# Start order of the first four matmul tiles after a split layer norm, PSUM staging of layer-norm squares, and an early activation-table switch

A Trainium2 kernel in raw Bass, reviewed for correctness before it was run.

## The reference

~~~python
import jax, jax.numpy as jnp
from jax import lax
import numpy as np
D_MODEL = 1024
BATCH = 1
SEQ = 512
DEPTH = 2
CHUNK = 64
CONV_W = 4
BR_W = 512
N_BRANCH = 3
DN_HEADS = 4
DN_DK = 128
DN_DV = 128
LRU_W = BR_W
LRU_BLOCKS = 8
LRU_BLK = LRU_W // LRU_BLOCKS
LRU_C = 8.0
LA_HEADS = 8
LA_HD = 64
LA_PAST = 8
LA_BAND = (LA_PAST + 1) * CHUNK
REL_CLIP = 128
MEM_LEN = 256
XA_HEADS = 4
XA_HD = D_MODEL // XA_HEADS
D_FF = 2816
ALPHA = (2 * DEPTH) ** 0.25
BETA = (8 * DEPTH) ** -0.25
LN_EPS = 1e-5
NORM_EPS = 1e-6
NEG_INF = -1e30
SPLITS = (DN_HEADS * DN_DK, DN_HEADS * DN_DK, DN_HEADS * DN_DV, DN_HEADS * DN_DV,
          DN_HEADS, DN_HEADS, LRU_W, LRU_W, LA_HEADS * LA_HD, LA_HEADS * LA_HD,
          LA_HEADS * LA_HD, N_BRANCH * D_MODEL)
N_IN = sum(SPLITS)
kernel_name = "hybrid_deltanet_rglru_chunkattn_deepnorm"
def layer_norm(x, g, b):
    xf = x.astype(jnp.float32)
    mu = xf.mean(-1, keepdims=True)
    var = jnp.square(xf - mu).mean(-1, keepdims=True)
    return ((xf - mu) * lax.rsqrt(var + LN_EPS) * g.astype(jnp.float32)
            + b.astype(jnp.float32)).astype(x.dtype)
def swiglu(x, w12, w3):
    g, u = jnp.split(x @ w12, 2, axis=-1)
    return (jax.nn.silu(g) * u) @ w3
def causal_dwconv(x, w):
    c = x.shape[-1]
    return lax.conv_general_dilated(
        x, w[:, None, :].astype(x.dtype), window_strides=(1,),
        padding=[(CONV_W - 1, 0)], dimension_numbers=('NWC', 'WIO', 'NWC'),
        feature_group_count=c)
def l2norm(t):
    return t * lax.rsqrt(jnp.sum(t * t, axis=-1, keepdims=True) + NORM_EPS)
def chunk_gated_delta(q, k, v, g, beta):
    b_, s_, h, dk = q.shape
    dv = v.shape[-1]
    n = s_ // CHUNK
    def chunks(t):
        t = t.reshape((b_, n, CHUNK, h) + t.shape[3:])
        return jnp.moveaxis(t, (1, 3), (0, 2))
    qc, kc, vc = chunks(q), chunks(k), chunks(v)
    G = jnp.cumsum(chunks(g), axis=-1)
    bc = chunks(beta)
    idx = jnp.arange(CHUNK)
    causal = idx[:, None] >= idx[None, :]
    decay = jnp.exp(jnp.where(causal, G[..., :, None] - G[..., None, :], -jnp.inf))
    kb = kc * bc[..., None]
    m = jnp.einsum('nbhid,nbhjd->nbhij', kb, kc) * decay
    m = jnp.where(idx[:, None] > idx[None, :], m, 0.0) + jnp.eye(CHUNK, dtype=m.dtype)
    rhs = jnp.concatenate([vc * bc[..., None], kb * jnp.exp(G)[..., None]], axis=-1)
    sol = lax.linalg.triangular_solve(m, rhs, left_side=True, lower=True,
                                      unit_diagonal=True)
    u, w = sol[..., :dv], sol[..., dv:]
    qk = jnp.einsum('nbhid,nbhjd->nbhij', qc, kc) * decay
    q_dec = qc * jnp.exp(G)[..., None]
    k_dec = kc * jnp.exp(G[..., -1:] - G)[..., None]
    g_last = jnp.exp(G[..., -1])
    def step(state, inp):
        qd, kd, u_i, w_i, qk_i, gl = inp
        v_new = u_i - jnp.einsum('bhck,bhkv->bhcv', w_i, state)
        o = (jnp.einsum('bhck,bhkv->bhcv', qd, state)
             + jnp.einsum('bhij,bhjv->bhiv', qk_i, v_new))
        state = state * gl[..., None, None] + jnp.einsum('bhck,bhcv->bhkv', kd, v_new)
        return state, o
    state0 = jnp.zeros((b_, h, dk, dv), jnp.float32)
    _, o = lax.scan(step, state0, (q_dec, k_dec, u, w, qk, g_last))
    return jnp.moveaxis(o, (0, 2), (1, 3)).reshape(b_, s_, h, dv)
def gated_deltanet(q, k, v, z, b, a, conv_w, a_log, dt_bias, norm_w):
    f32 = jnp.float32
    b_, s_ = q.shape[:2]
    qkv = jax.nn.silu(causal_dwconv(jnp.concatenate([q, k, v], axis=-1), conv_w))
    q, k, v = jnp.split(qkv.astype(f32), [DN_HEADS * DN_DK, 2 * DN_HEADS * DN_DK], axis=-1)
    q = l2norm(q.reshape(b_, s_, DN_HEADS, DN_DK)) * (DN_DK ** -0.5)
    k = l2norm(k.reshape(b_, s_, DN_HEADS, DN_DK))
    v = v.reshape(b_, s_, DN_HEADS, DN_DV)
    beta = jax.nn.sigmoid(b.astype(f32))
    g = -jnp.exp(a_log.astype(f32)) * jax.nn.softplus(a.astype(f32) + dt_bias.astype(f32))
    o = chunk_gated_delta(q, k, v, g, beta)
    zf = z.reshape(b_, s_, DN_HEADS, DN_DV).astype(f32)
    o = (o * lax.rsqrt(jnp.mean(o * o, axis=-1, keepdims=True) + NORM_EPS)
         * norm_w.astype(f32) * jax.nn.silu(zf))
    return o.reshape(b_, s_, DN_HEADS * DN_DV).astype(z.dtype)
def _lin_combine(e1, e2):
    a1, b1 = e1
    a2, b2 = e2
    return a1 * a2, a2 * b1 + b2
def rglru_branch(xb, gate_in, conv_w, conv_b, gate_w, gate_b, lam):
    f32 = jnp.float32
    b_, s_ = xb.shape[:2]
    xc = (causal_dwconv(xb, conv_w) + conv_b).astype(f32)
    blk = xc.reshape(b_, s_, LRU_BLOCKS, LRU_BLK)
    gates = jnp.einsum('bsnd,gnde->gbsne', blk, gate_w.astype(f32))
    gates = gates.reshape(2, b_, s_, LRU_W) + gate_b.astype(f32)[:, None, None, :]
    r = jax.nn.sigmoid(gates[0])
    i = jax.nn.sigmoid(gates[1])
    log_a = -LRU_C * r * jax.nn.softplus(-lam.astype(f32))
    a = jnp.exp(log_a)
    u = xc * i * jnp.sqrt(-jnp.expm1(2.0 * log_a))
    _, h = lax.associative_scan(_lin_combine, (a, u), axis=1)
    return (h * jax.nn.gelu(gate_in.astype(f32))).astype(xb.dtype)
def chunk_band_attention(q, k, v, rel_table):
    b_, s_ = q.shape[:2]
    n = s_ // CHUNK
    shp = (b_, n, CHUNK, LA_HEADS, LA_HD)
    q, k, v = q.reshape(shp), k.reshape(shp), v.reshape(shp)
    pad = ((0, 0), (LA_PAST, 0), (0, 0), (0, 0), (0, 0))
    kp, vp = jnp.pad(k, pad), jnp.pad(v, pad)
    kb = jnp.concatenate([kp[:, w:w + n] for w in range(LA_PAST + 1)], axis=2)
    vb = jnp.concatenate([vp[:, w:w + n] for w in range(LA_PAST + 1)], axis=2)
    s = jnp.einsum('bnqhd,bnkhd->bhnqk', q, kb,
                   preferred_element_type=jnp.float32) * (LA_HD ** -0.5)
    qi = jnp.arange(CHUNK)[:, None]
    kj = jnp.arange(LA_BAND)[None, :]
    rel = kj - LA_PAST * CHUNK - qi
    bias = rel_table.astype(jnp.float32)[:, jnp.clip(rel, -REL_CLIP, REL_CLIP) + REL_CLIP]
    valid = (jnp.arange(n)[:, None] - LA_PAST + kj // CHUNK) >= 0
    s = jnp.where(valid[None, None, :, None, :], s + bias[None, :, None], NEG_INF)
    p = jax.nn.softmax(s, axis=-1).astype(v.dtype)
    o = jnp.einsum('bhnqk,bnkhd->bnqhd', p, vb)
    return o.reshape(b_, s_, LA_HEADS * LA_HD)
def hybrid_mixer(x, w_in, dn_conv_w, dn_a_log, dn_dt_bias, dn_norm_w, lru_conv_w,
                 lru_conv_b, lru_gate_w, lru_gate_b, lru_lambda, la_rel_bias,
                 w_branch, w_out):
    b_, s_ = x.shape[:2]
    proj = x @ w_in
    (dq, dk, dv, dz, db, da, lx, lg, aq, ak, av, gl) = jnp.split(
        proj, np.cumsum(SPLITS)[:-1].tolist(), axis=-1)
    ya = gated_deltanet(dq, dk, dv, dz, db, da, dn_conv_w, dn_a_log, dn_dt_bias, dn_norm_w)
    yb = rglru_branch(lx, lg, lru_conv_w, lru_conv_b, lru_gate_w, lru_gate_b, lru_lambda)
    yc = chunk_band_attention(aq, ak, av, la_rel_bias)
    up = jnp.einsum('bsrc,rcd->bsrd', jnp.stack([ya, yb, yc], axis=2), w_branch)
    gates = jax.nn.sigmoid(gl.astype(jnp.float32)).reshape(b_, s_, N_BRANCH, D_MODEL)
    merged = jnp.sum(gates.astype(x.dtype) * up, axis=2)
    return merged @ w_out
def memory_cross_attention(x, mem, wq, wkv, wo):
    b_, s_ = x.shape[:2]
    q = (x @ wq).reshape(b_, s_, XA_HEADS, XA_HD)
    k, v = jnp.split(mem @ wkv, 2, axis=-1)
    k = k.reshape(b_, MEM_LEN, XA_HEADS, XA_HD)
    v = v.reshape(b_, MEM_LEN, XA_HEADS, XA_HD)
    s = jnp.einsum('bshd,bmhd->bhsm', q, k,
                   preferred_element_type=jnp.float32) * (XA_HD ** -0.5)
    p = jax.nn.softmax(s, axis=-1).astype(v.dtype)
    o = jnp.einsum('bhsm,bmhd->bshd', p, v).reshape(b_, s_, D_MODEL)
    return o @ wo
def setup_inputs(seed: int = 0) -> dict:
    key = jax.random.key(seed)
    ks = jax.random.split(key, 24)
    f32 = jnp.float32
    def nrm(k, shape, fan_in, scale=1.0):
        return jax.random.normal(k, shape, f32) * (scale * fan_in ** -0.5)
    x = jax.random.normal(ks[0], (BATCH, SEQ, D_MODEL), f32)
    mem = jax.random.normal(ks[1], (BATCH, MEM_LEN, D_MODEL), f32)
    ln_g = 1.0 + 0.02 * jax.random.normal(ks[2], (DEPTH, 4, D_MODEL), f32)
    ln_b = 0.02 * jax.random.normal(ks[3], (DEPTH, 4, D_MODEL), f32)
    ffn_w12 = nrm(ks[4], (DEPTH, 2, D_MODEL, 2 * D_FF), D_MODEL)
    ffn_w3 = nrm(ks[5], (DEPTH, 2, D_FF, D_MODEL), D_FF, BETA)
    mix_w_in = nrm(ks[6], (DEPTH, D_MODEL, N_IN), D_MODEL)
    dn_conv_w = nrm(ks[7], (DEPTH, CONV_W, 2 * DN_HEADS * DN_DK + DN_HEADS * DN_DV), CONV_W)
    dn_a_log = jnp.log(jax.random.uniform(ks[8], (DEPTH, DN_HEADS), f32, 1.0, 16.0))
    dt = jnp.exp(jax.random.uniform(ks[9], (DEPTH, DN_HEADS), f32,
                                    float(np.log(1e-3)), float(np.log(1e-1))))
    dn_dt_bias = dt + jnp.log(-jnp.expm1(-dt))
    dn_norm_w = 1.0 + 0.02 * jax.random.normal(ks[10], (DEPTH, DN_DV), f32)
    lru_conv_w = nrm(ks[11], (DEPTH, CONV_W, LRU_W), CONV_W)
    lru_conv_b = 0.01 * jax.random.normal(ks[12], (DEPTH, LRU_W), f32)
    lru_gate_w = nrm(ks[13], (DEPTH, 2, LRU_BLOCKS, LRU_BLK, LRU_BLK), LRU_BLK)
    lru_gate_b = 0.01 * jax.random.normal(ks[14], (DEPTH, 2, LRU_W), f32)
    a_c = jax.random.uniform(ks[15], (DEPTH, LRU_W), f32, 0.9, 0.999)
    a0 = a_c ** (1.0 / LRU_C)
    lru_lambda = jnp.log(a0) - jnp.log1p(-a0)
    la_rel_bias = 0.1 * jax.random.normal(ks[16], (DEPTH, LA_HEADS, 2 * REL_CLIP + 1), f32)
    w_branch = nrm(ks[17], (DEPTH, N_BRANCH, BR_W, D_MODEL), BR_W)
    mix_w_out = nrm(ks[18], (DEPTH, D_MODEL, D_MODEL), D_MODEL, BETA)
    xa_wq = nrm(ks[19], (DEPTH, D_MODEL, D_MODEL), D_MODEL)
    xa_wkv = nrm(ks[20], (DEPTH, D_MODEL, 2 * D_MODEL), D_MODEL)
    xa_wo = nrm(ks[21], (DEPTH, D_MODEL, D_MODEL), D_MODEL, BETA)
    return {"x": x, "mem": mem, "ln_g": ln_g, "ln_b": ln_b, "ffn_w12": ffn_w12,
            "ffn_w3": ffn_w3, "mix_w_in": mix_w_in, "dn_conv_w": dn_conv_w,
            "dn_a_log": dn_a_log, "dn_dt_bias": dn_dt_bias, "dn_norm_w": dn_norm_w,
            "lru_conv_w": lru_conv_w, "lru_conv_b": lru_conv_b, "lru_gate_w": lru_gate_w,
            "lru_gate_b": lru_gate_b, "lru_lambda": lru_lambda, "la_rel_bias": la_rel_bias,
            "w_branch": w_branch, "mix_w_out": mix_w_out, "xa_wq": xa_wq,
            "xa_wkv": xa_wkv, "xa_wo": xa_wo}
def reference(x, mem, ln_g, ln_b, ffn_w12, ffn_w3, mix_w_in, dn_conv_w, dn_a_log,
              dn_dt_bias, dn_norm_w, lru_conv_w, lru_conv_b, lru_gate_w, lru_gate_b,
              lru_lambda, la_rel_bias, w_branch, mix_w_out, xa_wq, xa_wkv, xa_wo):
    for l in range(DEPTH):
        x = layer_norm(ALPHA * x + 0.5 * swiglu(x, ffn_w12[l, 0], ffn_w3[l, 0]),
                       ln_g[l, 0], ln_b[l, 0])
        y = hybrid_mixer(x, mix_w_in[l], dn_conv_w[l], dn_a_log[l], dn_dt_bias[l],
                         dn_norm_w[l], lru_conv_w[l], lru_conv_b[l], lru_gate_w[l],
                         lru_gate_b[l], lru_lambda[l], la_rel_bias[l], w_branch[l],
                         mix_w_out[l])
        x = layer_norm(ALPHA * x + y, ln_g[l, 1], ln_b[l, 1])
        x = layer_norm(ALPHA * x + memory_cross_attention(x, mem, xa_wq[l], xa_wkv[l], xa_wo[l]),
                       ln_g[l, 2], ln_b[l, 2])
        x = layer_norm(ALPHA * x + 0.5 * swiglu(x, ffn_w12[l, 1], ffn_w3[l, 1]),
                       ln_g[l, 3], ln_b[l, 3])
    return x
_drawn_inputs = setup_inputs
def setup_inputs(seed=0):
    import zlib
    import numpy as np
    out = dict(_drawn_inputs(seed))
    spreads = {}
    factors = {'dn_norm_w': 8.0, 'lru_conv_b': 7.068, 'lru_gate_b': 64.0, 'la_rel_bias': 8.0}
    for name, (base, spread) in spreads.items():
        noise = np.random.default_rng([zlib.crc32(name.encode()), seed]).standard_normal(out[name].shape)
        drawn = base * np.exp(spread * noise) if base else spread * noise
        out[name] = __import__('jax').numpy.asarray(drawn.astype(out[name].dtype))
    for name, factor in factors.items():
        out[name] = (out[name] * factor).astype(out[name].dtype)
    return out
~~~

## The kernel before

This version passed the check below.

Parts that the change does not touch are left out, as marked.

~~~python
from contextlib import ExitStack, contextmanager
import numpy as np
import concourse.bass as bass
from concourse import mybir
F32 = mybir.dt.float32
F32R = mybir.dt.float32r
ALU = mybir.AluOpType
ACT = mybir.ActivationFunctionType
AX = mybir.AxisListType
P = 128
DEPTH = 2
SEQ = 512
DM = 1024
KD = DM // P
FF = 2816
KF = FF // P
BRW = 512
KB = BRW // P
NBR = 3
HA = 8
HDA = 64
HX = 4
MEM = 256
KM = MEM // P
HN = 4
CH = SEQ // P
REL = 128
ALPHA = (2 * DEPTH) ** 0.25
LN_EPS = 1e-5
NORM_EPS = 1e-6
NEG = -1e30
LRU_C = 8.0
LAYER_LINKS = 222
UNIT = 1024
SLOTS = 4
LEVELS = 7
PHASES = [("ffn_up0", 2 * KF, 2 * KF), ("ffn_down0", KD, 3 * KD), ("att_qk", 2 * KB, 2 * KB),
# ... lines 38 to 44 left out
TILES, UNITS = _t, _u
# ... lines 46 to 80 left out
MIXER = mixer_tiles()
MIXER_A = [sum(k[0] != "up" for k in MIXER[:t + 1]) for t in range(len(MIXER))]
MIXER_D = [sum(k[0] == "up" for k in MIXER[:t + 1]) for t in range(len(MIXER))]
INDEX = {k[:3]: t for t, k in enumerate(MIXER)}
PART = 2
FILL_LRU = 12
LRU_DRAIN = {0: 20, 1: 24, 3: 28}
FILL_AHEAD = {(0, "norm_cols"): 10, (0, "k_spread"): 4, (0, "q_spread"): 2, (0, "kk"): 2, (0, "k_turned"): 2,
              (HN - 1, "rms_cols"): 2, (HN - 1, "o_spread"): 2}
FILL = {"v_turned": 1, "kq": 1, "inv0_turned": 1, "w": 1}
# ... lines 91 to 93 left out
PARTS = [(KB if k[0] == "up" else KD) // PART for k in MIXER]
PARTS_TO = [sum(PARTS[:t + 1]) for t in range(len(MIXER))]
FILL_END = PARTS_TO[INDEX["gate", 0, 1]]
# ... lines 97 to 101 left out
OWNER = {"ffn_up0": "d", "ffn_down0": "d", "att_qk": "a", "att_v": "a", "lru_x": "a", "lru_g": "a", "mixer": "both",
         "mix_out": "d", "mem_k": "a", "x_qa": "a", "mem_v": "a", "x_qb": "a", "x_out": "d",
         "ffn_up1": "d", "ffn_down1": "d"}
FREE_D, FREE_A = {}, {}
# ... lines 106 to 110 left out
FREED_D, FREED_A = _d, _a
P_LNG, P_LNB = 0, 4 * KD
P_CW = P_LNB + 4 * KD
P_LCW = P_CW + HN * 12
P_LCB = P_LCW + KB * 4
P_GB = P_LCB + KB
P_LAM = P_GB + 2 * KB
P_NW = P_LAM + KB
P_ALOG = P_NW + 1
P_DT = P_ALOG + 1
PAR = P_DT + 1
KEYS_OUT = {0: (0,), 1: (1,), 2: (2,), 3: (3, 4), 4: (5, 6), 5: (7,)}
X_PARTS = 4
X_VALUES = {0: (0, 1, 2), 1: (3, 4, 5), 2: (6, 7)}
X_QUERIES = {3: [(0, 0), (0, 1), (0, 2)], 4: [(0, 3), (1, 0), (1, 1)], 5: [(1, 2), (1, 3)],
             6: [(2, 0), (2, 1)], 7: [(2, 2), (2, 3)], 8: [(3, 0), (3, 1)], 9: [(3, 2), (3, 3)]}
X_VALUES_OUT = 2
X_QUERY_OUT = {4: 0, 5: 1, 7: 2, 9: 3}
X_OUT_AHEAD = {11: [(0, 0)], 12: [(1, 0)], 13: [(0, 1)], 14: [(1, 1)], 15: [(0, 2), (1, 2)]}
X_AHEAD = 2
C_ID, C_CAUSAL, C_FLIP, C_LEVEL = 0, P, 2 * P, 3 * P
CONST = (3 + LEVELS) * P
HALF = SEQ // 2
TILES_OF = {0: "ffn_down0", 2: "x_out", 3: "ffn_down1"}
SPLIT = {0: (KD - 1,), 1: (), 2: (KD - 3, KD - 2, KD - 1), 3: (KD - 1,)}
# ... lines 136 to 146 left out
LN_TILES = [x for norm in range(4) for x in tile_steps(norm)]
LN_ADDS = [x for x in LN_TILES if x[1]]
LN_SQ_ADDS = [x for x in LN_ADDS if x[1] < KD - 1]
LN_AHEAD = [x for x in LN_TILES if x[2] == 0]
LN_STATS = [(norm, half) for norm in range(4) for half in halves_of(norm)]
LN_RATES = [(norm, half, x) for norm, half in LN_STATS for x in range(2)]
LN_ROWS = [(norm, half, d) for norm, half in LN_STATS for d in range(KD)]
LAST_TILE = ["s0", "r0", 0, 1, 2, "t7", 3, "s1", 4, "r1", 5, 6, 7]
LN_ORDER = {0: LAST_TILE, 2: ["s0", "r0", "t5", 0, 1, "t6", 2, "t7", 3, 4, "s1", 5, "r1", 6, 7], 3: LAST_TILE}
SUMS_AT = {0: 5, 2: 3, 3: 5}
SPREAD_AT = {0: 13, 2: 10, 3: 13}
# ... lines 158 to 222 left out
DVE_LATE = (1, 2, 4)
# ... lines 224 to 233 left out
DN_PE = delta_steps(lambda n: only(n, "kk", "k_turned"), pe_beside, pe_core, pe_tail, lambda p: only(p, "rms_cols", "o_spread"))
DN_ACT = delta_steps(lambda n: only(n, "kg"), act_beside, act_core, act_tail, lambda p: [(HN, "std")] + only(p, "z_th", "y_hi"))
DN_DVE = only(0, "conv1", "conv0") + delta_steps(lambda n: only(n, "m", "c0", "kd"), dve_beside, dve_core, dve_tail,
                     lambda p: [(HN, "rate")] + only(p, "z_gate", "o_normed", "y", "y_lo"))
CORE = {x for h in range(HN) for x in pe_core(h, lambda s: []) + pe_tail(h, [])}
LRU_BESIDE_DVE = ({4 * p + 5 + n: ("conv", p, n) for p in range(KB) for n in range(4)}
                  | {4 * p + 21 + n: ("g_arg", p, n) for p in range(KB) for n in range(2)}
                  | {4 * p + 24: ("g_gate", p, 0) for p in range(KB)})
LRU_BESIDE_ACT = {4 * p + 4: ("x", p) for p in range(KB)} | {4 * p + 20: ("g_sq", p) for p in range(KB)} | {
    4 * p + 23: ("g_th", p) for p in range(KB)}
LRU_BESIDE_END = 4 * (KB - 1) + 25
LRU_ACT = [(f"{x}{p}",) for p in range(KB) for x in ("g_sq", "g_th")]
LRU_ACT += [(f"{x}{p}",) for p in range(KB) for x in ("r", "i", "a", "s", "sq")]
LRU_ACT += [(f"q{p}",) for p in range(KB)] + [(f"y_hi{p}",) for p in range(KB)]
LRU_DVE = [(f"conv{p}",) for p in range(KB)] + [(f"{x}{p}",) for p in range(KB) for x in ("g_arg", "g_gate")]
LRU_DVE += [(f"{x}{p}",) for p in range(KB) for x in ("q", "xi")]
LRU_DVE += [(x,) for p in range(KB) for x in ([f"h{p}", f"y{p}"] + ([f"y_lo{p - 1}"] if p else []))] + [(f"y_lo{KB - 1}",)]
def trunk(nc, xT, memT, stream, par_d, ba_w_d, gate_w_d, table_d, const_d, ext_d, outT):
    with ExitStack() as ctx:
        def sem(name):
            return ctx.enter_context(nc.semaphore(name))
        def sb(name, shape, dt=F32, scope=ctx):
            return scope.enter_context(nc.sbuf_tensor(name, shape, dt))
# ... lines 257 to 395 left out
        acc = ctx.enter_context(nc.psum_tensor("acc", [P, 4, SEQ], F32))
        aux = ctx.enter_context(nc.psum_tensor("aux", [P, 4, SEQ], F32))
# ... lines 398 to 412 left out
        ROUNDS = DEPTH * UNITS // SLOTS
        block = ctx.enter_context(nc.Block())
        @block.sync
        def _(sp):
            x_rows = xT.rearrange("(k p) t -> p k t", p=P)
            for s in range(SLOTS):
                sp.dma_start(raw[:, s, :], stream[s]).then_inc(unit_loaded[s], 16)
                if s < 2:
                    sp.dma_start(xf[:, :, tokens(s)], x_rows[:, :, tokens(s)]).then_inc(x_loaded[s], 16)
            with sp.Fori(1, ROUNDS) as i:
                for s in range(SLOTS):
# ... lines 424 to 426 left out
            for half in range(2):
                for d in range(KD):
                    sp.wait_ge(affine.sem, affine.after(DEPTH - 1, 3, half, d))
                    sp.dma_start(out_rows[:, d, tokens(half)], xf[:, d, tokens(half)]).then_inc(out_stored, 16)
            sp.wait_ge(out_stored, 2 * KD * 16)
        @block.gpsimd
        def _(pool):
# ... lines 434 to 436 left out
            pool.memset(eps_rms[:, :], NORM_EPS).then_inc(consts_set, 1)
            pool.memset(eps_l2[:, :], 4 * NORM_EPS).then_inc(consts_set, 1)
            pool.memset(eps_0[:, :], 0.0).then_inc(consts_set, 1)
            pool.memset(rms_w[:, :], 4.0 / P).then_inc(consts_set, 1)
# ... lines 441 to 453 left out
        def _(pe):
# ... lines 455 to 492 left out
            def x_half(half):
                return lambda k: (xh[:, k, tokens(half)], xl[:, k, tokens(half)])
            def first_pairs(l, name, half, ready, groups, behind, begins=True):
                low_ready, low_waited = {}, set()
                for at, group in enumerate(groups + [[]]):
                    for n, k in group:
                        if n == 0:
                            low_ready[k] = ready(k)
                        if k == 0 and half != 1:
                            unit_here(l, UNIT0[name] + n)
                        c = slice(k * P, (k + 1) * P)
                        first = mm(acc[:, n, tokens(half)], wh[:, n, c], xh[:, k, tokens(half)], k == 0, False)
                        if begins and k == 0 and n == 0 and half != 1:
                            first.then_inc(unit_begun, 1)
                        mm(acc[:, n, tokens(half)], wl[:, n, c], xh[:, k, tokens(half)], False, False)
                    for n, k in groups[at - 1] if at else []:
                        if k not in low_waited:
                            low_waited.add(k)
                            low_ready[k]()
                        mm(acc[:, n, tokens(half)], wh[:, n, k * P:(k + 1) * P], xl[:, k, tokens(half)], False, k == KD - 1)
                    if at in behind:
                        behind[at]()
            def first_rows(l, name, half, ready, together):
                for n in range(4):
                    unit(acc[:, n, tokens(half)], n, range(together, KD), together, x_half(half), False, True,
                         ready if n == 0 else None, begins=n > 0).then_inc(acc_ready.sem, 1)
            def late_fourth(joins, rows_):
                groups = [[(n, k) for n in range(3)] for k in range(joins)]
                groups.append([(n, joins) for n in range(3)] + [(3, k) for k in range(joins + 1)])
                return groups + [[(n, k) for n in range(4)] for k in range(joins + 1, rows_)]
            def first_halves(l, name, norm):
                groups = late_fourth(3, KD)
                of, norm = (l, norm - 1) if norm else (l - 1, 3)
                pe.wait_ge(freed_d.sem, freed_d.at(of, FREE_D[TILES_OF[norm]] + KD - 1))
                if OWNER[name] == "a":
                    free_bank(l, name, 0)
                first_pairs(l, name, 0, normed(of, norm, 0), groups,
                            {1: lambda: half_sums(of, norm, 1), 5: lambda: half_spread(of, norm, 1)})
                together = KD - 2
                ready = normed(of, norm, 1)
                first_pairs(l, name, 1, ready, [[(n, k) for n in range(4)] for k in range(together)], {})
                first_rows(l, name, 1, ready, together)
            def half_free(l, norm, d, half):
                if half == 0:
                    free_bank(l, TILES_OF[norm], d - 3)
                elif d < KD - 1:
                    at = SPLIT[norm].index(d)
                    if at == 0:
                        free_bank(l, TILES_OF[norm], SPLIT[norm][0])
                    else:
                        pe.wait_ge(ahead_evicted.sem, ahead_evicted.after(l, norm, SPLIT[norm][at - 1], 0))
            def half_sums(l, norm, half):
                pe.wait_ge(sq_added.sem, sq_added.after(l, *tile_before(norm, KD - 1, half)))
                for n, c in enumerate(chunks(half)):
                    mm(aux[:, 0, n:n + 1], sq_sum[:, c * P:(c + 1) * P], mean_w[:, 0:1], n == 0, False)
                pe.wait_ge(y_added.sem, y_added.after(l, norm, KD - 1, half))
                for n, c in enumerate(chunks(half)):
                    last = mm(aux[:, 0, 2 + n:3 + n], y_sum[:, c * P:(c + 1) * P], mean_w[:, 0:1], False, True)
                means_ready.done(last, norm, half)
                pe.wait_ge(y_sq.sem, y_sq.after(l, norm, KD - 1, half))
                for n, c in enumerate(chunks(half)):
                    last = mm(aux[:, 0, n:n + 1], tmp[3][:, c * P:(c + 1) * P], mean_w[:, 0:1], False, True)
                sums_ready.done(last, norm, half)
            def half_spread(l, norm, half):
# ... lines 557 to 561 left out
            def split_tiles(l, name, norm, pieces):
                tiles_ = SPLIT[norm]
                for half in range(2):
                    steps = [(d, u, k, at, ready) for d in tiles_ for u, k, at, ready in pieces(d)]
                    for n, (d, u, k, at, ready) in enumerate(steps):
                        opens = n == 0 or steps[n - 1][0] != d
                        new_unit = n == 0 or steps[n - 1][1] != u
                        closes = n == len(steps) - 1 or steps[n + 1][0] != d
                        if opens:
                            half_free(l, norm, d, half)
# ... lines 572 to 591 left out
            def first_four(l, name, norm):
                free_bank(l, name, 0)
                ready, together = normed(l, norm - 1), KD - 2
                first_pairs(l, name, None, ready, late_fourth(3, together), {})
                first_rows(l, name, None, ready, together)
            def first_by_arrival(name):
                free_bank(0, name, 0)
                together = KD - 2
                groups = [[(n, k) for n in range(3) for k in range(KD) if max(2 * n, k) == at] for at in range(KD)]
                groups.append([(3, k) for k in range(KD)])
                first_pairs(0, name, 0, normed(-1, 3, 0), groups, {}, begins=False)
                ready = normed(-1, 3, 1)
                first_pairs(0, name, 1, ready, [[(n, k) for n in range(4)] for k in range(together)], {})
# ... lines 605 to 611 left out
            def norm_sums(l, norm, beside=None):
                pe.wait_ge(sq_added.sem, sq_added.after(l, norm, KD - 2, None))
                for c in range(CH):
                    first = mm(aux[:, c, 0:1], sq_sum[:, c * P:(c + 1) * P], mean_w[:, 0:1], True, False)
                    if c == 0 and beside is None:
                        first.then_inc(unit_begun, 1)
# ... lines 618 to 620 left out
                means_ready.done(last, norm, None)
                pe.wait_ge(y_sq.sem, y_sq.after(l, norm, KD - 1, None))
                for c in range(CH):
                    last = mm(aux[:, c, 0:1], tmp[3][:, c * P:(c + 1) * P], mean_w[:, 0:1], False, True)
# ... lines 625 to 660 left out
            def attention(l):
# ... lines 662 to 688 left out
                for m in range(4):
                    mm(aux[:, m, :], flip, bias[:, 2 * m:2 * m + 2, :]).then_inc(bias_flipped.sem, 1)
                pe.wait_ge(bias_copied.sem, bias_copied.at(l, 2))
                def score(n):
# ... lines 693 to 744 left out
            def rg_lru(l):
                pe.wait_ge(lru_dve.sem, lru_dve.after(l, f"conv{KB - 1}"))
                pe.wait_ge(mix_par_loaded[0], l * 16 + 16)
                for p in range(KB):
                    if p >= 2:
                        pe.wait_ge(lru_dve.sem, lru_dve.after(l, f"xi{p - 2}"))
                    for g in range(2):
                        mm(aux[:, 2 * (p % 2) + g, :], gate_w[:, g, p, :], lc[:, p, :]).then_inc(lru_gates.sem, 1)
                    if p == 1:
                        fill(l, PARTS[0] - 1)
# ... lines 755 to 1008 left out
            def cross_attention(l):
                first_four(l, "x_qa", 2)
                def score(n):
# ... lines 1012 to 1017 left out
                    for m in range(2):
                        last = mm(aux[:, n % 2, 0:MEM], xq[:, 2 * h + m, i * P:(i + 1) * P], xk[:, 2 * h + m, :], m == 0, m == 1)
                    last.then_inc(x_scores.sem, 1)
                def turn(n):
# ... lines 1022 to 1024 left out
                    for j in range(KM):
                        last = pe.transpose(aux[:, 2 + n % 2, j * P:(j + 1) * P], x_sc(n)[:, j * P:(j + 1) * P], ident)
                    last.then_inc(x_turned.sem, 1)
                def values(h):
# ... lines 1029 to 1085 left out
        HALF_STEP = 0.5 * 0.5 / ALPHA
        GATE_STEP = 0.5 / ALPHA
        GELU_IN = float(np.sqrt(2.0 / np.pi))
        @block.scalar
        def _(act):
            chain = Chain(act, act_step)
            def fn(out, in_, func, **kw):
                return act.activation(out, in_, func, **kw)
            def tile_ready(l, name, n):
                act.wait_ge(acc_ready.sem, acc_ready.at(l, TILE0[name] + 1) + n)
            def ffn_inner(l, which):
                up = f"ffn_up{which}"
                with act.Fori(0, KF // 2) as i:
                    for m in range(2):
                        tile_ready(l, up, i * 4 + 2 * m)
                        act.wait_ge(freed_d.sem, freed_d.at(l, FREE_D[up] + 2 * m) + i * 4)
                        fn(tmp[0][:, :], acc[:, 2 * m, :], ACT.Tanh, scale=0.5).then_inc(silu_th.sem, 1)
                        act.wait_ge(freed_d.sem, freed_d.at(l, FREE_D[up] + 2 * m + 2) + i * 4)
                        fn(hh[:, i * 2 + m, :], tmp[2][:, :], ACT.Copy).then_inc(inner_hi.sem, 1)
            def out_projection(l, name, norm):
                def square(d, half):
                    if half == 0:
                        act.wait_ge(ahead_evicted.sem, ahead_evicted.after(l, norm, d, 0))
                    else:
                        act.wait_ge(freed_d.sem, freed_d.at(l, FREE_D[name] + 1 + d))
                    if d >= 2:
                        act.wait_ge(sq_added.sem, sq_added.after(l, *tile_before(norm, d, half)))
                    t = tokens(half)
                    y_sq.done(fn((tmp[3] if d else sq_sum)[:, t], xf[:, d, t], ACT.Square), norm, d, half)
                for _, d, half in tile_steps(norm):
                    if half != 1:
                        square(d, half)
                fn(rooted[:, :], eps_l2[:, :], ACT.Sqrt, bias=eps_0[:, :])
                return square
            def layer_norm(l, norm, beside=None, loads=None, square=None):
                def root(half):
                    cs = slice(chunks(half)[0], chunks(half)[-1] + 1)
                    act.wait_ge(variance.sem, variance.after(l, norm, half))
                    deviation.done(fn(stat[:, 2, cs], stat[:, 2, cs], ACT.Sqrt, bias=eps_0[:, :]), norm, half)
                def row(d, half):
                    t = tokens(half)
                    act.wait_ge(centred.sem, centred.after(l, norm, half, d))
                    c = norm * KD + d
                    affine.done(fn(xf[:, d, t], xf[:, d, t], ACT.Identity, scale=par[:, P_LNG + c:P_LNG + c + 1],
                                   bias=par[:, P_LNB + c:P_LNB + c + 1]), norm, half, d)
                    act.wait_ge(affine.sem, affine.after(l, norm, half, d))
                    x_hi.done(fn(xh[:, d, t], xf[:, d, t], ACT.Copy), norm, half, d)
                root(halves_of(norm)[0])
                act.wait_ge(par_loaded, l * 16 + 16)
                if SPLIT[norm]:
                    for step in LN_ORDER[norm][2:]:
                        if step == "s1":
                            root(1)
                            if loads is not None:
                                loads(l)
                        elif isinstance(step, int):
                            row(step, 0)
                        elif step[0] == "t":
                            square(int(step[1]), 1)
                for d in range(KD):
                    row(d, halves_of(norm)[-1])
                    if beside is not None:
                        beside(l, d)
            def attention(l):
                for n in range(2 * KB):
                    tile_ready(l, "att_qk", n)
                    dst, scale = (aq[:, n, :], HDA ** -0.5) if n < KB else (ak[:, n - KB, :], 1.0)
                    fn(dst, acc[:, n % 4, :], ACT.Copy, scale=scale).then_inc(freed_a.sem, 1)
                    if n == KB - 1:
                        delta_rows(l)
                for t in range(CH):
                    tile_ready(l, "att_v", t)
                    fn(av[:, t, :], acc[:, t, :], ACT.Copy).then_inc(freed_a.sem, 1)
                act.wait_ge(lam_arg.sem, lam_arg.at(l, 1))
                fn(lam[:, 2, :], lam[:, 1, :], ACT.Exp, scale=-1.0).then_inc(lam_exp.sem, 1)
                act.wait_ge(cols_ready.sem, cols_ready.at(l, 1))
                fn(cols[:, 2, :, :], cols[:, 0, :, :], ACT.Exp).then_inc(cols_exp.sem, 1)
                for m in range(2):
                    act.wait_ge(bias_flipped.sem, bias_flipped.at(l, m + 3))
                    fn(bias[:, 2 * m + 4:2 * m + 6, :], aux[:, m + 2, :].rearrange("p (h k) -> p h k", h=2),
                       ACT.Copy).then_inc(bias_copied_late.sem, 1)
                def turned_copy(n):
                    h, i = divmod(n, CH)
                    act.wait_ge(turned.sem, turned.at(l, n + 1))
                    act.wait_ge(att_out.sem, att_out.at(l, h))
                    fn(pt[:, 0:i + 1, i * P:(i + 1) * P], tiles(aux[:, 2 + n % 2, :])[:, 0:i + 1, :],
                       ACT.Copy).then_inc(turned_out.sem, 1)
                def out_copy(pair):
# ... lines 1174 to 1189 left out
            def lru_beside(l, n):
# ... lines 1191 to 1194 left out
                elif step == "g_sq":
                    if p:
                        act.wait_ge(lru_act.sem, lru_act.after(l, f"g_th{p - 1}"))
                    tile_ready(l, "lru_g", p)
                    lru_act.done(fn(tmp[0][:, :], acc[:, 2 + p % 2, :], ACT.Square), f"g_sq{p}")
                    fn(lg[:, p, :], acc[:, 2 + p % 2, :], ACT.Copy).then_inc(freed_a.sem, 1)
                elif step == "g_th":
                    act.wait_ge(lru_dve.sem, lru_dve.after(l, f"g_arg{p}"))
                    lru_act.done(fn(tmp[1][:, :], tmp[0][:, :], ACT.Tanh, scale=GELU_IN), f"g_th{p}")
            def rg_lru(l):
                def dve(step):
# ... lines 1206 to 1210 left out
                for p in range(KB):
                    r_in, i_in = (aux[:, 2 * (p % 2) + g, :] for g in range(2))
                    act.wait_ge(lru_gates.sem, lru_gates.at(l, 2 * p + 1))
                    done(fn(lr[:, p, :], r_in, ACT.Tanh, scale=0.5, bias=lam[:, 6, p:p + 1]), f"r{p}")
                    act.wait_ge(lru_gates.sem, lru_gates.at(l, 2 * p + 2))
                    done(fn(i_in, i_in, ACT.Tanh, scale=0.5, bias=lam[:, 7, p:p + 1]), f"i{p}")
                    own(f"r{p}")
                    done(fn(lx[:, p, :], lr[:, p, :], ACT.Exp, scale=lam[:, 4, p:p + 1], bias=lam[:, 4, p:p + 1]), f"a{p}")
                    done(fn(r_in, lr[:, p, :], ACT.Tanh, scale=lam[:, 5, p:p + 1], bias=lam[:, 5, p:p + 1]), f"s{p}")
                    own(f"a{p}")
                    done(fn(tmp[2 + p % 2][:, :], lx[:, p, :], ACT.Square), f"sq{p}")
                    if p == 1:
                        mixer_tile(l, 0)
# ... lines 1224 to 1234 left out
            def delta_rows(l):
                act.wait_ge(row_arg.sem, row_arg.at(l, 1))
                fn(tmp[1][0:HN, :], tmp[0][0:HN, :], ACT.Exp, scale=-1.0)
                fn(nea[0:HN, 0:1], par[0:HN, P_ALOG:P_ALOG + 1], ACT.Exp).then_inc(row_exp.sem, 1)
                fn(rows[32:32 + HN, :], B7[32:32 + HN, :], ACT.Tanh, scale=0.5).then_inc(beta_th.sem, 1)
            def mixer_tile(l, t):
                kind, a, b = MIXER[t][:3]
# ... lines 1242 to 1255 left out
                elif a == 0 or b:
                    act.wait_ge(freed_d.sem, freed_d.at(l, FREE_D["mixer"] + MIXER_D[INDEX["up", 1, b - 1 if a else KD - 1]]))
                fn(gt[:, slot, :], acc[:, t % 4, :], ACT.Tanh, scale=0.5).then_inc(freed_a.sem, 1)
            drained = [KB]
            def drain(l, count):
# ... lines 1261 to 1344 left out
            def merge(l):
                def split(d):
                    act.wait_ge(merged.sem, merged.at(l, d + 1))
                    fn(mh[:, d, :], xf[:, d, :], ACT.Copy).then_inc(merged_hi.sem, 1)
                for d in range(0, KD, 2):
                    drain(l, PARTS_TO[INDEX["gate", 0, d + 1]])
# ... lines 1351 to 1406 left out
            for half in range(2):
                act.wait_ge(x_loaded[half], 16)
                for k in range(KD):
                    fn(xh[:, k, tokens(half)], xf[:, k, tokens(half)], ACT.Copy).then_inc(x_hi.sem, 1)
            with act.Fori(0, DEPTH) as l:
                act.wait_ge(x_hi.sem, x_hi.before(l))
# ... lines 1413 to 1436 left out
        def _(dve):
            chain = Chain(dve, dve_step)
            link = chain.link
            tt_, ts_, stt_ = dve.tensor_tensor, dve.tensor_scalar, dve.scalar_tensor_tensor
            def tile_ready(l, name, n):
                dve.wait_ge(acc_ready.sem, acc_ready.at(l, TILE0[name] + 1) + n)
            def low(dst, whole, high):
                return tt_(dst, whole, high.bitcast(F32), ALU.subtract)
            def ffn_inner(l, which):
                up = f"ffn_up{which}"
                with dve.Fori(0, KF // 2) as i:
                    for m in range(2):
# ... lines 1449 to 1452 left out
                        tile_ready(l, up, i * 4 + (2 * m + 1))
                        tt_(tmp[2][:, :], tmp[1][:, :], acc[:, 2 * m + 1, :], ALU.mult).then_inc(freed_d.sem, 1)
                        dve.wait_ge(inner_hi.sem, inner_hi.at(l, which * KF + 1) + j)
                        low(hl[:, j, :], tmp[2][:, :], hh[:, j, :]).then_inc(inner_lo.sem, 1)
            def out_projection(l, name, norm, factor, parts=False):
                def tile(d, half):
                    t = tokens(half)
                    if parts:
                        tt_(xf[:, d, :], xh[:, d, :].bitcast(F32), xl[:, d, :].bitcast(F32), ALU.add).then_inc(x_whole.sem, 1)
                        dve.wait_ge(x_whole.sem, x_whole.at(l, 1) + d)
                    if half == 0:
                        dve.wait_ge(ahead_ready.sem, ahead_ready.after(l, norm, d, 0))
                    else:
                        tile_ready(l, name, d)
                    evicted = stt_(xf[:, d, t], half_bank(norm, d, half)[:, t], factor, xf[:, d, t], ALU.mult, ALU.add)
                    if half == 0:
                        ahead_evicted.done(evicted, norm, d, 0)
                    else:
                        evicted.then_inc(freed_d.sem, 1)
                    if d == 0:
                        return
                    if half == 0:
                        dve.wait_ge(ahead_evicted.sem, ahead_evicted.after(l, norm, d, 0))
                    else:
                        dve.wait_ge(freed_d.sem, freed_d.at(l, FREE_D[name] + 1 + d))
                    before = tile_before(norm, d, half)
                    if d >= 2:
                        dve.wait_ge(y_added.sem, y_added.after(l, *before))
                    y_added.done(tt_(y_sum[:, t], xf[:, 0, t] if d == 1 else y_sum[:, t], xf[:, d, t], ALU.add), norm, d, half)
                    if d == KD - 1:
                        return
                    dve.wait_ge(y_sq.sem, y_sq.after(l, norm, d, half))
                    if d >= 2:
                        dve.wait_ge(sq_added.sem, sq_added.after(l, *before))
                    sq_added.done(tt_(sq_sum[:, t], sq_sum[:, t], tmp[3][:, t], ALU.add), norm, d, half)
                for _, d, half in tile_steps(norm):
                    if half != 1:
                        tile(d, half)
                return tile
            def layer_norm(l, norm, tile=None):
                def sums(half):
                    cs = slice(chunks(half)[0], chunks(half)[-1] + 1)
                    mean, sq = ((acc[:, 3, 0:CH], aux[:, :, 0:1].rearrange("p c a -> p (c a)")) if half is None else
                                (aux[:, 0, 2:4], aux[:, 0, 0:2]))
                    dve.wait_ge(means_ready.sem, means_ready.after(l, norm, half))
                    dve.wait_ge(sums_ready.sem, sums_ready.after(l, norm, half))
                    link(dve.tensor_copy(stat[:, 0, cs], mean))
                    link(tt_(stat[:, 1, cs], stat[:, 0, cs], stat[:, 0, cs], ALU.mult))
                    link(stt_(stat[:, 2, cs], stat[:, 1, cs], -1.0, sq, ALU.mult, ALU.add))
                    variance.done(ts_(stat[:, 2, cs], stat[:, 2, cs], 0.0, LN_EPS / ALPHA ** 2, ALU.max, ALU.add), norm, half)
                def rates_of(half):
                    cs = slice(chunks(half)[0], chunks(half)[-1] + 1)
                    dve.wait_ge(deviation.sem, deviation.after(l, norm, half))
                    rate_ready.done(dve.reciprocal(stat[:, 3, cs], stat[:, 2, cs]), norm, half, 0)
                    dve.wait_ge(rate_ready.sem, rate_ready.after(l, norm, half, 0))
                    rate_ready.done(tt_(stat[:, 4, cs], stat[:, 0, cs], stat[:, 3, cs], ALU.mult), norm, half, 1)
                def split(d, half):
                    t = tokens(half)
                    dve.wait_ge(x_hi.sem, x_hi.after(l, norm, half, d))
                    x_lo.done(low(xl[:, d, t], xf[:, d, t], xh[:, d, t]), norm, half, d)
                def row(d, half):
                    t = tokens(half)
                    if d == 0:
                        dve.wait_ge(rate_spread.sem, rate_spread.after(l, norm, half, 0))
                    link(tt_(xf[:, d, t], xf[:, d, t], spread_bank(half, 0)[:, t], ALU.mult))
                    if d == 0:
                        dve.wait_ge(rate_spread.sem, rate_spread.after(l, norm, half, 1))
                    centred.done(tt_(xf[:, d, t], xf[:, d, t], spread_bank(half, 1)[:, t], ALU.subtract), norm, half, d)
                    if d >= 1:
                        split(d - 1, half)
# ... lines 1523 to 1540 left out
            def softplus(out, x, e, t, u, n_rows):
                link(ts_(t, e, 2.0, None, ALU.add))
                link(dve.reciprocal(t, t))
                link(tt_(t, e, t, ALU.mult))
                link(tt_(u, t, t, ALU.mult))
                link(ts_(e, u, 1.0 / 15, None, ALU.mult))
                for k in range(6, 0, -1):
# ... lines 1548 to 1551 left out
            def attention(l):
# ... lines 1553 to 1557 left out
                for m in range(2):
                    dve.wait_ge(bias_flipped.sem, bias_flipped.at(l, m + 1))
                    dve.tensor_copy(bias[:, 2 * m:2 * m + 2, :], aux[:, m, :].rearrange("p (h k) -> p h k", h=2)).then_inc(bias_copied.sem, 1)
                dve.wait_ge(bias_copied.sem, bias_copied.at(l, 2))
                dve.wait_ge(bias_copied_late.sem, bias_copied_late.at(l, 2))
# ... lines 1563 to 1572 left out
                for n in range(HA * CH):
                    h, i = divmod(n, CH)
                    bank = aux[:, n % 2, :]
                    if n >= CH:
                        dve.wait_ge(turned.sem, turned.at(l, n - CH + 1))
# ... lines 1578 to 1581 left out
                    near = slice(max(i - 1, 0) * P, (i + 1) * P)
                    tt_(sc[:, i, near], bank[:, near], bias[:, h, (0 if i else P):2 * P], ALU.add).then_inc(biased.sem, 1)
                    dve.wait_ge(biased.sem, biased.at(l, n + 1))
                    dve.tensor_reduce(neg_max[:, n:n + 1], sc[:, i, 0:(i + 1) * P], AX.X, ALU.max, negate=True).then_inc(row_max.sem, 1)
# ... lines 1586 to 1594 left out
            def col(c):
                return par[:, c:c + 1]
            def conv_part(n, dst, src, weight, add=None):
                if n == 0:
                    if add is None:
# ... lines 1600 to 1606 left out
            def lru_rates(l):
                lam_p = par[:, P_LAM:P_LAM + KB]
                link(ts_(lam[:, 0, :], lam_p, -1.0, None, ALU.mult))
                tt_(lam[:, 1, :], lam[:, 0, :], lam_p, ALU.max).then_inc(lam_arg.sem, 1)
                link(ts_(lam[:, 6:8, :], par[:, P_GB:P_GB + 2 * KB].rearrange("p (g k) -> p g k", g=2), 0.5, None, ALU.mult))
            def lru_rates_out(l):
# ... lines 1613 to 1659 left out
            def delta_rows(l):
# ... lines 1661 to 1664 left out
                link(ts_(tmp[0][r, :], row_f, -1.0, None, ALU.mult))
                tt_(tmp[0][r, :], tmp[0][r, :], row_f, ALU.max).then_inc(row_arg.sem, 1)
                dve.wait_ge(row_exp.sem, row_exp.at(l, 1))
                link(softplus(row_f, row_f, tmp[1][r, :], tmp[2][r, :], tmp[3][r, :], HN))
# ... lines 1669 to 1680 left out
            def mixer_tile(l, t):
# ... lines 1682 to 1687 left out
                if r == 1:
                    stt_(xf[:, d, :], gate, 1.0, acc[:, t % 4, :], ALU.add, ALU.mult).then_inc(freed_d.sem, 1)
                    return
                stt_(gate, gate, 1.0, acc[:, t % 4, :], ALU.add, ALU.mult).then_inc(freed_d.sem, 1)
                dve.wait_ge(freed_d.sem, freed)
                if r == 0:
                    dve.wait_ge(partial.sem, partial.at(l, d + 1))
                tt_(xf[:, d, :], xf[:, d, :], gate, ALU.add).then_inc((partial if r else merged).sem, 1)
            def drain(l, count):
                while drained[0] < len(MIXER) and PARTS_TO[drained[0]] <= count:
# ... lines 1698 to 1833 left out
            def merge(l):
                def low_part(d):
                    dve.wait_ge(merged_hi.sem, merged_hi.at(l, d + 1))
                    low(ml[:, d, :], xf[:, d, :], mh[:, d, :]).then_inc(merged_lo.sem, 1)
                for d in range(0, KD, 2):
                    drain(l, PARTS_TO[INDEX["up", 0, d + 1]])
# ... lines 1840 to 1845 left out
            def cross_attention(l):
# ... lines 1847 to 1854 left out
                for n in range(HX * CH):
                    dve.wait_ge(x_scores.sem, x_scores.at(l, n + 1))
                    dve.tensor_reduce(x_negmax[:, n:n + 1], aux[:, n % 2, 0:MEM], AX.X, ALU.max, negate=True).then_inc(x_row_max.sem, 1)
                    if n >= 1:
                        normalise(n - 1)
# ... lines 1860 to 1866 left out
            for half in range(2):
                for k in range(KD):
                    dve.wait_ge(x_hi.sem, half * KD + k + 1)
                    low(xl[:, k, tokens(half)], xf[:, k, tokens(half)], xh[:, k, tokens(half)]).then_inc(x_lo.sem, 1)
            with chain.loop(DEPTH, LAYER_LINKS) as l:
                ffn_inner(l, 0)
# ... lines 1873 to 1889 left out
def pack(x, mem, ln_g, ln_b, ffn_w12, ffn_w3, mix_w_in, dn_conv_w, dn_a_log, dn_dt_bias, dn_norm_w, lru_conv_w,
         lru_conv_b, lru_gate_w, lru_gate_b, lru_lambda, la_rel_bias, w_branch, mix_w_out, xa_wq, xa_wkv, xa_wo):
    A = np.asarray
# ... lines 1893 to 1962 left out
def kernel(**inputs):
# ... lines 1964 to 1967 left out
    ins = {n: nc.dram_tensor(n, a.shape, mybir.dt.from_np(a.dtype), kind="ExternalInput").ap() for n, a in arrays.items()}
    ext_d = nc.dram_tensor("rel_scratch", (HA, 3 * P - 1), F32).ap()
    out = nc.dram_tensor("out_xT", (DM, SEQ), F32, kind="ExternalOutput").ap()
# ... lines 1971 to 1975 left out
~~~

## The change

The change shortens the stretch around the split layer norms. `late_tiles(2, 4)` lets output tiles 0 and 1 start on the first normalised rows, brings tile 2 in at row 2 and tile 3 at row 4, and catches up the rows they skipped. The squares of the middle tiles go to PSUM bank `aux[:, 0, :]` instead of `tmp[3]`, so ScalarE writes its nearer memory and VectorE adds from there. A dummy Tanh after the second root moves the table switch off the critical path.

~~~diff
--- before.py
+++ after.py
@@ -519,10 +519,17 @@
             def late_fourth(joins, rows_):
                 groups = [[(n, k) for n in range(3)] for k in range(joins)]
                 groups.append([(n, joins) for n in range(3)] + [(3, k) for k in range(joins + 1)])
                 return groups + [[(n, k) for n in range(4)] for k in range(joins + 1, rows_)]
+            def late_tiles(third, fourth):
+                groups = []
+                for k in range(KD):
+                    groups.append([(n, k) for n in range(4) if n < 2 or k >= (third, fourth)[n - 2]])
+                    for n, joins in ((2, third), (3, fourth)):
+                        groups[-1] += [(n, m) for m in range(k)] if k == joins else []
+                return groups
             def first_halves(l, name, norm):
-                groups = late_fourth(3, KD)
+                groups = late_tiles(2, 4)
                 of, norm = (l, norm - 1) if norm else (l - 1, 3)
                 pe.wait_ge(freed_d.sem, freed_d.at(of, FREE_D[TILES_OF[norm]] + KD - 1))
                 if OWNER[name] == "a":
                     free_bank(l, name, 0)
@@ -1110,9 +1117,10 @@
                         act.wait_ge(freed_d.sem, freed_d.at(l, FREE_D[name] + 1 + d))
                     if d >= 2:
                         act.wait_ge(sq_added.sem, sq_added.after(l, *tile_before(norm, d, half)))
                     t = tokens(half)
-                    y_sq.done(fn((tmp[3] if d else sq_sum)[:, t], xf[:, d, t], ACT.Square), norm, d, half)
+                    dst = sq_sum if d == 0 else tmp[3] if d == KD - 1 else aux[:, 0, :]
+                    y_sq.done(fn(dst[:, t], xf[:, d, t], ACT.Square), norm, d, half)
                 for _, d, half in tile_steps(norm):
                     if half != 1:
                         square(d, half)
                 fn(rooted[:, :], eps_l2[:, :], ACT.Sqrt, bias=eps_0[:, :])
@@ -1135,8 +1143,9 @@
                 if SPLIT[norm]:
                     for step in LN_ORDER[norm][2:]:
                         if step == "s1":
                             root(1)
+                            fn(rooted[:, :], eps_l2[:, :], ACT.Tanh)
                             if loads is not None:
                                 loads(l)
                         elif isinstance(step, int):
                             row(step, 0)
@@ -1483,9 +1492,9 @@
                         return
                     dve.wait_ge(y_sq.sem, y_sq.after(l, norm, d, half))
                     if d >= 2:
                         dve.wait_ge(sq_added.sem, sq_added.after(l, *before))
-                    sq_added.done(tt_(sq_sum[:, t], sq_sum[:, t], tmp[3][:, t], ALU.add), norm, d, half)
+                    sq_added.done(tt_(sq_sum[:, t], sq_sum[:, t], aux[:, 0, t], ALU.add), norm, d, half)
                 for _, d, half in tile_steps(norm):
                     if half != 1:
                         tile(d, half)
                 return tile
~~~

## The check

The check is the build for the chip, then a run in the instruction-level simulator with its race detector on. The run must end, and the outputs must be finite and agree with the reference within bounds. The ways it can end:

A. it passes
B. a data race: two accesses to the same memory (SBUF, PSUM or DRAM) that nothing orders, a PSUM bank conflict among them
C. a semaphore race: a wait that different increments can meet, or an increment or clear that is not ordered with a wait and can change what the wait sees
D. deadlock or hang: instructions wait on each other for ever, whether the build finds the cycle, the simulator stops, or the run times out
E. NaN or inf turns up in an output or on the way
F. wrong values: finite, but they differ from the reference by more than the check allows
G. a read of memory that was never written or still holds another tile's data, or an access out of bounds
H. the build refuses the kernel: no space, an operand or instruction that the hardware rules do not allow, or a check of the builder such as low-precision accumulation
I. the chip stops the program with an error

## The review, before the run

**Least trusted: the order inside `late_tiles`.** With `third = 2`, `fourth = 4`, the first append at k = 2 already admits n = 2, because `k >= (third, fourth)[n - 2]` is `2 >= 2`. The catch-up `[(n, m) for m in range(k)]` is then added after it.
- Group 2 is (0,2), (1,2), **(2,2)**, (2,0), (2,1).
- Group 4 is (0,4), (1,4), (2,4), **(3,4)**, (3,0), (3,1), (3,2), (3,3).

The replaced `late_fourth` listed `(3, k) for k in range(joins + 1)`, so k = 0 always came first. `first_pairs` depends on that in two ways.

1. **Weights.** The wait for a unit's weights is taken only at `if k == 0 and half != 1: unit_here(l, UNIT0[name] + n)`.
   - For (2,2), PE reads `wh[:, 2, c]` and `wl[:, 2, c]` before that wait. Tile 3 does the same at (3,4).
   - Only units 0 and 1 have been waited for by (2,2). The waits in between (`ready(k)` and `half_sums`: `sq_added`, `y_added`, `y_sq`) concern ScalarE and VectorE norm work. None visibly follows the writer of `wh`/`wl`.
   - The later `unit_here` at (2,0) cannot order an earlier read. The stream has usually been prepared in time, but no semaphore says so. A happens-before race detector should report this.
   - Slot 3 looks tighter. `unit_begun` appears to be the release for the preceding unit's slot, and here it fires on the first n = 0, k = 0 matmul. The slot may therefore be refilled only a few groups before (3,4).

2. **Accumulation.** The start flag is `k == 0`.
   - (2,2) runs with start false, so it adds to or overwrites whatever bank 2 holds.
   - (2,0) then runs with start true. The Trainium skill's PSUM page says such a matmul clears the written bits and overwrites its output.
   - The `wh*xh` and `wl*xh` terms of row block 2 for tile 2, and of row block 4 for tile 3, are lost over tokens 0–255. The `wh*xl` terms survive because they come one group later.
   - That removes nearly one eighth of each dot product. It happens in every `first_halves` call, so the outputs would be far off even if the race stayed silent.

**Squares in `aux[:, 0, :]`.**
- RAW: ScalarE writes, and VectorE waits `y_sq.after(l, norm, d, half)` before adding.
- WAR: the next square waits `sq_added` of `tile_before`.
- PE's sums go to `aux[:, 0, 0:4]`; for the unsplit norm the sums of squares go to column 0 of each bank. They wait for the `sq_added` of tile KD-2, so no reader of the squares in the bank remains.
- Norm 2 squares tiles 5 and 6 of half 1 after `half_sums` for half 0. The order is `sums_ready`, VectorE `s0`, `variance`, ScalarE `root(0)`, then `t5`, so PE and VectorE have left bank 0.
- Tile KD-1 keeps `tmp[3]`, which PE needs as a stationary operand. `sq_sum` still takes d = 0.
- Residual doubt: `half_bank` and `spread_bank` are not shown. The sums already lived in bank 0, so it is unlikely that either shares it at that time.

**Operands.** The output is fp32, 512 columns fill exactly one bank, and the VectorE add has one PSUM and one SBUF input. This is legal.

**Dummy Tanh.** It writes `rooted` from `eps_l2`, which the existing Sqrt preload also uses. It follows `root(1)`, and the later Identity and Copy are available in every table set.

**Counts.** There are still eight groups, so `behind` at 1 and 5 still fires. All 32 (n, k) pairs appear once. Each n still gets one `unit_here`, and the `unit_begun` and `acc_ready` increments are unchanged. No hang follows.

**Bank release.** Tiles 2 and 3 start no earlier than before, so the accumulator WAR waits still cover them.

The race detector should speak during the run, before the final comparison. If unit waits happen to cover more units than the one named, wrong values remain.

A 3%, B 67%, C 1%, D 1%, E 1%, F 24%, G 2%, H 1%, I 0%

Forecast: B.

## The result

The version failed with a data race.

~~~text
RaceCondition: Single-core race (core 0)
READ(wh) without proper synchronization with prior op WRITE(wh) which is Pool instruction #153, but this READ is only synchronized with Pool instructions through #152.
Prior Instruction I-195 :  PL TensorScalarPtr out=[dt.float32r@wh_set+2048:[[4096, 128], [1, 1024]]] in=[dt.float32@raw_set+2048:[[4096, 128], [1, 1024]], 1, 0] op0=AluOpType.mult reverse0=False op1=AluOpType.add reverse1=False apply_transpose=False is_tensor_scalar_addr=False is_scalar_tensor_tensor=False is_tensor_tensor_scan=False negate_second_output=False  update:S[hi_step]++1
Current Instruction I-1283 :  PE Matmult out=[dt.float32@acc_set+1024:[[2048, 128], [1, 256]]] in=[dt.float32r@xh_set+1024:[[4096, 128], [1, 256]], dt.float32r@wh_set+2304:[[4096, 128], [1, 128]]] start_tensor_calc=False stop_tensor_calc=False tile_size=(128, 128) tile_position=(0, 0) 
~~~

## The repair

A later version passed the same check. Against the failing version:

~~~diff
--- before.py
+++ after.py
@@ -517,21 +517,21 @@
                     unit(acc[:, n, tokens(half)], n, range(together, KD), together, x_half(half), False, True,
                          ready if n == 0 else None, begins=n > 0).then_inc(acc_ready.sem, 1)
             def late_fourth(joins, rows_):
                 groups = [[(n, k) for n in range(3)] for k in range(joins)]
                 groups.append([(n, joins) for n in range(3)] + [(3, k) for k in range(joins + 1)])
                 return groups + [[(n, k) for n in range(4)] for k in range(joins + 1, rows_)]
             def late_tiles(third, fourth):
                 groups = []
                 for k in range(KD):
-                    groups.append([(n, k) for n in range(4) if n < 2 or k >= (third, fourth)[n - 2]])
+                    groups.append([(n, k) for n in range(4) if n < 2 or k > (third, fourth)[n - 2]])
                     for n, joins in ((2, third), (3, fourth)):
-                        groups[-1] += [(n, m) for m in range(k)] if k == joins else []
+                        groups[-1] += [(n, m) for m in range(k + 1)] if k == joins else []
                 return groups
             def first_halves(l, name, norm):
                 groups = late_tiles(2, 4)
                 of, norm = (l, norm - 1) if norm else (l - 1, 3)
                 pe.wait_ge(freed_d.sem, freed_d.at(of, FREE_D[TILES_OF[norm]] + KD - 1))
                 if OWNER[name] == "a":
                     free_bank(l, name, 0)
                 first_pairs(l, name, 0, normed(of, norm, 0), groups,
                             {1: lambda: half_sums(of, norm, 1), 5: lambda: half_spread(of, norm, 1)})
~~~

## Why

**The fault.** In `late_tiles` the admission test is `k >= (third, fourth)[n - 2]`, and the catch-up appended after it is `[(n, m) for m in range(k)]`. `first_halves` calls it with `late_tiles(2, 4)`. For k = 2 the first line already admits tile 2, because `2 >= 2`. Group 2 therefore reads (0,2), (1,2), (2,2), (2,0), (2,1), and group 4 ends (3,4), (3,0), (3,1), (3,2), (3,3). Each joining tile begins at its newest row, and row 0 comes after it.

`first_pairs` walks a group in list order. It takes a unit's wait only under `if k == 0 and half != 1: unit_here(l, UNIT0[name] + n)`. When it reaches (2,2) it has called `unit_here` for n = 0 and n = 1 only. It then issues the matmul on `wh[:, n, c]` with n = 2, and `unit_here` for n = 2 comes one pair later.

**The message.** The printed offsets name this pair.
- The Pool instruction writes `wh_set+2048`, 1024 elements. With `UNIT = 1024` that is slot 2.
- PE reads 128 elements at `wh_set+2304`. The difference is 256 = 2 × 128, so it is row block k = 2 of slot 2.
- The moving operand is `xh_set+1024`, which is 2 × 512, so k = 2 again.
- The output is `acc_set+1024`, also 2 × 512, so bank n = 2. It takes 256 columns with no further offset, so it is half 0.
- `start_tensor_calc=False` agrees with a start flag of `k == 0`.

So the instruction is the first matmul of (2,2). PE's waits reach Pool instruction #152, and the write to slot 2 is #153. The Pool write is called the prior operation, so in this run it came first; nothing made it come first.

**A second fault from the same order.** The pair (2,0) starts accumulation in bank 2 after (2,2) has written there. The `wh*xh` and `wl*xh` terms of row 2 for tile 2 would be dropped, and likewise row 4 for tile 3. The run stopped at the race, so no wrong value was shown; this rests on reading the code.

**The repair.** Two lines change. `k > (third, fourth)[n - 2]` keeps the joining tile out of the ordinary list at its joining row, and `range(k + 1)` puts that row at the end of the catch-up. Group 2 becomes (0,2), (1,2), (2,0), (2,1), (2,2); group 4 ends (3,0) to (3,4).

Now `unit_here` for each tile precedes its first read, and the start flag falls on its first matmul. This cures the race rather than silencing it, and it restores the lost terms too. Calling `unit_here` at a tile's first appearance, with the order left alone, would remove only the race and leave the late start (not run).

The squares in `aux[:, 0, :]`, the VectorE add from that bank and the extra Tanh stay as they were in the version that passed. They have no part in the failure.

**Not settled.** The body of `unit_here` and the owner of Pool instruction #152 are not printed. Nor is it shown which call of `first_halves` raised the message. Tile 3 would be expected to race in the same way, but the message names only tile 2.

## On a chip

Yes: PE could multiply by whatever slot 2 of `wh` held before Pool's write, since no wait orders the two; this rests on the code and the tool message. Even with the weights in time, the late start on (2,0) would overwrite the (2,2) terms, because a matmul that starts a group clears the written bits and overwrites its output, as the Trainium skill's page "PSUM — Partial Sum Buffer" states; no chip run is shown.

## The review in hindsight

The review named the cause and the right letter. The step that decided it was writing out the generated lists for `late_tiles(2, 4)` and seeing (2,2) ahead of (2,0). It then asked what `first_pairs` hangs on `k == 0`, and found both the weight wait and the start flag.

The message confirms the pair it put in bold: slot 2, row block 2, bank 2, start false. It also kept the lost partial sums as a separate consequence and judged that the race detector would stop the run before any comparison.

Its remark that slot 3 might be released through `unit_begun` and refilled only a few groups before (3,4) stayed a guess and was not tested. The places it closed as safe, the `aux` staging and the Tanh, stand unchanged in the version that passed.

## What to carry to other kernels

When a generator of loop indices is rewritten, expand it with its real arguments and read the pairs in issue order; a check that every pair occurs once does not show that the order is right. Then look in the consumer for anything tied to a special index, such as `k == 0`, and confirm that it falls where the consumer needs it for every tile; here `k == 0` had to come first. Here one such index carried both the wait for the weights and the accumulation start flag, so one misplaced pair broke both.
